# A change to a kernel

A Trainium2 kernel in Tile. Each change is traced through the code before it is run; then its result is given, and at the end why.

## The inputs

From the reference program:

~~~python
D_MODEL = 1024
BATCH = 1
SEQ = 2048
DEPTH = 1
HEAD_DIM = 64
D_MIX = D_MODEL
RG_WIDTH = 3 * D_MIX // 8
HG_WIDTH = 3 * D_MIX // 8
SC_WIDTH = D_MIX - RG_WIDTH - HG_WIDTH
RG_HEADS = RG_WIDTH // HEAD_DIM
HG_HEADS = HG_WIDTH // HEAD_DIM
RG_CONV = 4
SC_CONV = 3
FFN_CONV = 3
RG_C = 8.0
HG_CHUNK = 64
D_FF = 2816
PLE_DIM = 256
EPS = 1e-6
PROJ_SIZES = [RG_WIDTH, RG_WIDTH,
              HG_WIDTH, HG_WIDTH, HG_WIDTH, HG_WIDTH,
              SC_WIDTH, SC_WIDTH, SC_WIDTH]
N_PROJ = sum(PROJ_SIZES)
PROJ_SPLITS = [int(s) for s in np.cumsum(PROJ_SIZES)[:-1]]
kernel_name = 'hymba_style_rglru_hgrn2_shortconv_hybrid'
_drawn_inputs = setup_inputs
def setup_inputs(seed: int = 0) -> dict:
    key = jax.random.key(seed)
    ks = jax.random.split(key, 24)
    n = jax.random.normal
    f32 = jnp.float32
    u = jax.random.uniform(ks[10], (DEPTH, RG_WIDTH), f32, 0.9, 0.999)
    a0 = u ** (1.0 / RG_C)
    rg_lambda = jnp.log(a0) - jnp.log1p(-a0)
    return {
        'x': n(ks[0], (BATCH, SEQ, D_MODEL), f32),
        'p': n(ks[1], (DEPTH, BATCH, SEQ, PLE_DIM), f32),
        'norm_mix_gain': 1.0 + 0.02 * n(ks[2], (DEPTH, D_MODEL), f32),
        'w_in': n(ks[3], (DEPTH, D_MODEL, N_PROJ), f32) * D_MODEL ** -0.5,
        'rg_conv_w': n(ks[4], (DEPTH, RG_CONV, RG_WIDTH), f32) * RG_CONV ** -0.5,
        'rg_conv_b': 0.01 * n(ks[5], (DEPTH, RG_WIDTH), f32),
        'rg_w_r': n(ks[6], (DEPTH, RG_HEADS, HEAD_DIM, HEAD_DIM), f32) * HEAD_DIM ** -0.5,
        'rg_b_r': 0.01 * n(ks[7], (DEPTH, RG_HEADS, HEAD_DIM), f32),
        'rg_w_i': n(ks[8], (DEPTH, RG_HEADS, HEAD_DIM, HEAD_DIM), f32) * HEAD_DIM ** -0.5,
        'rg_b_i': 0.01 * n(ks[9], (DEPTH, RG_HEADS, HEAD_DIM), f32),
        'rg_lambda': rg_lambda,
        'hg_lower_bounds': 0.1 * n(ks[11], (DEPTH, HG_WIDTH), f32),
        'sc_conv_w': n(ks[12], (DEPTH, SC_CONV, SC_WIDTH), f32) * SC_CONV ** -0.5,
        'mix_out_gain': 1.0 + 0.02 * n(ks[13], (DEPTH, D_MIX), f32),
        'w_out': n(ks[14], (DEPTH, D_MIX, D_MODEL), f32) * D_MIX ** -0.5,
        'norm_ffn_gain': 1.0 + 0.02 * n(ks[15], (DEPTH, D_MODEL), f32),
        'ffn_w_up': n(ks[16], (DEPTH, D_MODEL, 2 * D_FF), f32) * D_MODEL ** -0.5,
        'ffn_conv_w': n(ks[17], (DEPTH, FFN_CONV, 2 * D_FF), f32) * FFN_CONV ** -0.5,
        'ffn_w_down': n(ks[18], (DEPTH, D_FF, D_MODEL), f32) * D_FF ** -0.5,
        'ple_w_proj': n(ks[19], (DEPTH, PLE_DIM, D_MODEL), f32) * PLE_DIM ** -0.5,
        'ple_w_gate': n(ks[20], (DEPTH, D_MODEL, D_MODEL), f32) * D_MODEL ** -0.5,
        'final_norm_gain': 1.0 + 0.02 * n(ks[21], (D_MODEL,), f32),
    }
def setup_inputs(seed=0):
    import zlib
    import numpy as np
    out = dict(_drawn_inputs(seed))
    spreads = {}
    factors = {'rg_b_r': 23.712,
     'rg_b_i': 8.0,
     'mix_out_gain': 4.031,
     'norm_ffn_gain': 5.063,
     'final_norm_gain': 7.536}
    for name, (base, spread) in spreads.items():
        noise = np.random.default_rng([zlib.crc32(name.encode()), seed]).standard_normal(out[name].shape)
        drawn = base * np.exp(spread * noise) if base else spread * noise
        out[name] = __import__('jax').numpy.asarray(drawn.astype(out[name].dtype))
    for name, factor in factors.items():
        out[name] = (out[name] * factor).astype(out[name].dtype)
    return out
~~~

## The kernel

This version passes the check below.

~~~python
from contextlib import ExitStack
import numpy as np
import concourse.bass as bass
import concourse.tile as tile
from concourse import mybir
from concourse._compat import with_exitstack
F32 = mybir.dt.float32
F32R = mybir.dt.float32r
I32 = mybir.dt.int32
AF = mybir.ActivationFunctionType
ALU = mybir.AluOpType
AX = mybir.AxisListType
P = 128
SEQ = 2048
NH = 2
TH = SEQ // NH
CH = 512
NC = TH // CH
D = 1024
KD = D // P
DFF = 2816
NJ = DFF // P
PLE = 256
NP = PLE // P
EPS = 1e-6
C = 64
NL = 6
JG = 4
VCOLS = [("g1", 8), ("g2", 8), ("g3", 8), ("gm", 8), ("rcw", 12), ("rcb", 3), ("rbr", 3), ("rbi", 3),
         ("lam", 3), ("hlb", 3), ("scw", 6), ("fcw", 132)]
VOFF = {}
NV = 0
for _n, _w in VCOLS:
    VOFF[_n] = NV
    NV += _w
KIDENT, KONES, KBLK = 0, 128, 256
NK = 384
@with_exitstack
def trunk(ctx, tc, xT, pT, w_in, w_out, w_up, w_down, w_pp, w_pg, wr_bd, wi_bd, vecs, consts, masks, out):
    nc = tc.nc
    cp = ctx.enter_context(tc.tile_pool(name="cp", bufs=1))
    wp = ctx.enter_context(tc.tile_pool(name="wp", bufs=3))
    bp = ctx.enter_context(tc.tile_pool(name="bp", bufs=34))
    sp = ctx.enter_context(tc.tile_pool(name="sp", bufs=4))
    mm = ctx.enter_context(tc.tile_pool(name="mm", bufs=2, space=bass.MemoryType.PSUM))
    sm = ctx.enter_context(tc.tile_pool(name="sm", bufs=4, space=bass.MemoryType.PSUM))
    ACT = nc.scalar.activation
    TT = nc.vector.tensor_tensor
    TS = nc.vector.tensor_scalar
    STT = nc.vector.scalar_tensor_tensor
    MUL, ADD, SUB = ALU.mult, ALU.add, ALU.subtract
    MM = nc.tensor.matmul
    uid = [0]
    def nm(s):
        uid[0] += 1
        return f"{s}_{uid[0]}"
    def t4(name="t4", dt=F32):
        return bp.tile([P, TH], dt, tag="b", name=nm(name))
    def split_chunk(src, name):
        t = t4(name, F32R)
        split(t[:, :CH], t[:, CH:], src)
        return t
    def t2(name="t2"):
        return sp.tile([P, CH], F32, tag="t2", name=nm(name))
    def ps2(name="ps2"):
        return mm.tile([P, TH], F32, tag="mm", name=nm(name))
    def ps1(n=CH, name="ps1"):
        return sm.tile([P, n], F32, tag="sm", name=nm(name))
    def cks(c):
        return slice(c * CH, (c + 1) * CH)
    wlist = []
    def ffn_order():
        ev = []
        groups = [list(range(j0, min(j0 + JG, NJ))) for j0 in range(0, NJ, JG)]
        for gi, js in enumerate(groups):
            for i, j in enumerate(js):
                ev.append(("up", j, None))
                if gi > 0 and i == (0 if gi < len(groups) - 1 else len(js) - 1):
                    ev.append(("down", gi - 1, groups[gi - 1]))
        ev.append(("down", len(groups) - 1, groups[-1]))
        return ev
    def kc(w):
        return w.rearrange("p k c -> p (k c)")
    IN_UNITS = [9, 6, 12, 15, 10, 7, 13, 16, 11, 8, 14, 17, 0, 3, 1, 4, 2, 5, 20, 22, 18, 21, 23, 19]
    for _ in range(NH):
        wlist += [kc(w_in[m]) for m in IN_UNITS]
        wlist += [kc(w_out[m]) for _ in range(NC) for m in range(KD)]
        for ev, i, js in ffn_order():
            if ev == "up":
                wlist += [kc(w_up[i]), kc(w_up[NJ + i])]
            else:
                per = KD // len(js)
                for m0 in range(0, KD, per):
                    wlist.append(w_down[m0 : m0 + per, :, js[0] : js[-1] + 1, :].rearrange("m p j c -> p m (j c)"))
        wlist += [kc(w_pg[m]) for _ in range(NC) for m in range(KD)]
    wq = []
    wpos = [0]
    def w_issue():
        if wpos[0] >= len(wlist):
            return
        src = wlist[wpos[0]]
        wpos[0] += 1
        w = wp.tile([P, 2, D], F32R, tag="w", name=nm("w"))
        raw = wp.tile([P, D], F32, tag="wr", name=nm("wr"), bufs=2)
        dst = raw
        if len(src.shape) == 3:
            dst = dst.rearrange("p (a b) -> p a b", b=src.shape[2])
        nc.sync.dma_start(dst, src)
        split(w[:, 0, :], w[:, 1, :], raw)
        wq.append(w)
    def w_next(ahead=2):
        while len(wq) <= ahead and wpos[0] < len(wlist):
            w_issue()
        return wq.pop(0)
    def split(hi, lo, src):
        ACT(hi, src, AF.Copy)
        TT(lo, src, hi.bitcast(F32), op=SUB)
    def wsl(w, k):
        return w[:, 0, k * P : (k + 1) * P], w[:, 1, k * P : (k + 1) * P]
    def mm3(ps, wk, rk, start, stop):
        MM(ps, wk[0], rk[0], start=start, stop=False)
        MM(ps, wk[0], rk[1], start=False, stop=False)
        MM(ps, wk[1], rk[0], start=False, stop=stop)
    def hsl(t):
        return t[:, :CH], t[:, CH:]
    def proj_gen(ps, w, hs, order=None, k0=0, k1=KD):
        order = order or list(range(KD))
        for i in range(k0, k1):
            k = order[i]
            mm3(ps, wsl(w, k), hsl(hs[k]), i == 0, i == len(order) - 1)
            yield
    def run(g):
        for _ in g:
            pass
    kt = cp.tile([P, NK], F32, name="kt")
    nc.scalar.dma_start(kt, consts)
    ident = kt[:, KIDENT : KIDENT + P]
    onecol = kt[:, KONES : KONES + 1]
    blk = kt[:, KBLK : KBLK + P]
    vt = cp.tile([P, NV], F32, name="vt")
    nc.scalar.dma_start(vt, vecs)
    def vec(name, i):
        o = VOFF[name] + i
        return vt[:, o : o + 1]
    epsc = cp.tile([P, 1], F32, name="epsc")
    nc.vector.memset(epsc, EPS)
    class Norm:
        def __init__(self):
            self.acc = None
        def add(self, src):
            sq = t2("sq")
            ACT(sq, src, AF.Square)
            if self.acc is None:
                self.acc = sq
            else:
                TT(self.acc, self.acc, sq, op=ADD)
        def rstd(self):
            pm = ps1(4, "pm")
            for t in range(4):
                MM(pm[:, t : t + 1], self.acc[:, t * P : (t + 1) * P], onecol, start=True, stop=True)
            v = sp.tile([P, 16], F32, tag="tiny", name=nm("v"), bufs=4)
            m, r, s, u = (v[:, 4 * i : 4 * i + 4] for i in range(4))
            TS(m, pm, 1.0 / D, EPS, op0=MUL, op1=ADD)
            ACT(s, m, AF.Sqrt)
            nc.vector.reciprocal(r, s)
            TT(u, r, r, op=MUL)
            TT(u, u, m, op=MUL)
            TS(u, u, -0.5, 1.5, op0=MUL, op1=ADD)
            TT(r, r, u, op=MUL)
            self.r = r
        def bcast(self):
            pr = ps1(name="pr")
            for t in range(4):
                MM(pr[:, t * P : (t + 1) * P], self.r[:, t : t + 1].to_broadcast([P, P]), ident, start=True, stop=True)
            return pr
    def head_norm(y, gain, scale=1.0):
        sq = t4("sqh")
        ACT(sq, y, AF.Square, scale=scale)
        yield
        for c in range(NC):
            pm = ps1(name="pmh")
            MM(pm, blk, sq[:, cks(c)], start=True, stop=True)
            ACT(sq[:, cks(c)], pm, AF.Ln, bias=epsc)
        ACT(sq, sq, AF.Exp, scale=-0.5)
        STT(y, y, gain, sq, op0=MUL, op1=MUL)
    ms = cp.tile([P, 64], F32, name="ms")
    nc.vector.memset(ms, 0.0)
    lam = vt[:, VOFF["lam"] : VOFF["lam"] + 3]
    c_neg, c_y, c_s, c_s2, c_p, nc8, pc8 = (ms[:, 3 * i : 3 * i + 3] for i in range(7))
    lbw, lbs, hlb, hom = (ms[:, 24 + 3 * i : 27 + 3 * i] for i in range(4))
    g8 = ms[:, 40:43]
    def derived():
        TS(c_neg, lam, -1.0, None, op0=MUL)
        TT(c_y, lam, c_neg, op=ALU.min)
        ACT(c_y, c_y, AF.Exp)
        hl = vt[:, VOFF["hlb"] : VOFF["hlb"] + 3]
        TT(lbw, hl, hl, op=SUB)
        ACT(lbw, lbw, AF.Exp)
        nc.vector.reciprocal(lbs, lbw)
        TT(lbw, lbw, lbs, op=MUL)
        TT(hlb, lbw, lbw, op=SUB)
        TS(hom, hlb, -1.0, 1.0, op0=MUL, op1=ADD)
        TS(c_s, c_y, 2.0, None, op0=ADD)
        nc.vector.reciprocal(c_s2, c_s)
        TT(c_s, c_y, c_s2, op=MUL)
        TT(c_s2, c_s, c_s, op=MUL)
        nc.vector.memset(c_p, 1.0 / 17)
        for i in (15, 13, 11, 9, 7, 5, 3, 1):
            TT(c_p, c_p, c_s2, op=MUL)
            TS(c_p, c_p, 1.0 / i, None, op0=ADD)
        TT(c_p, c_p, c_s, op=MUL)
        TS(c_neg, c_neg, 0.0, None, op0=ALU.max)
        STT(c_p, c_p, 2.0, c_neg, op0=MUL, op1=ADD)
        TS(pc8, c_p, 8.0, None, op0=MUL)
        TS(nc8, c_p, -8.0, None, op0=MUL)
        TS(g8, vt[:, VOFF["gm"] + 3 : VOFF["gm"] + 6], 0.125, None, op0=MUL)
    rgw = cp.tile([P, 2, 3, P], F32, name="rgw")
    mk = cp.tile([P, NL, C], I32, name="mk")
    utail = cp.tile([P, 3, 3], F32, name="utail")
    ctail = cp.tile([P, 2, 2], F32, name="ctail")
    ftail = cp.tile([P, 2 * NJ, 2], F32, name="ftail")
    hcar = cp.tile([P, 3], F32, name="hcar")
    scar = cp.tile([P, 3, C], F32, name="scar")
    def conv(dst, src, taps, bias, tail, first, last):
        n = len(taps)
        if bias is None:
            ACT(dst, src, AF.Copy, scale=taps[0])
        else:
            ACT(dst, src, AF.Identity, scale=taps[0], bias=bias)
        for d in range(1, n):
            STT(dst[:, d:TH], src[:, 0 : TH - d], taps[d], dst[:, d:TH], op0=MUL, op1=ADD)
            if not first:
                STT(dst[:, 0:d], tail[:, n - 1 - d : n - 1], taps[d], dst[:, 0:d], op0=MUL, op1=ADD)
        if not last:
            nc.vector.tensor_copy(tail, src[:, TH - n + 1 : TH])
    def h_apply(hf, c, pr, xs=None):
        ts = []
        for k in range(KD):
            s = t2("hx")
            if xs is None:
                nc.gpsimd.dma_start(s, xT[k, :, hf * TH + c * CH : hf * TH + (c + 1) * CH])
            STT(s, xs[k][:, cks(c)] if xs else s, vec("g1", k), pr, op0=MUL, op1=MUL)
            ts.append(split_chunk(s, "h"))
        return ts
    def stats_stream(hf, c):
        n = Norm()
        for k in range(KD):
            s = t2("xs")
            nc.gpsimd.dma_start(s, xT[k, :, hf * TH + c * CH : hf * TH + (c + 1) * CH])
            ACT(s, s, AF.Square)
            if n.acc is None:
                n.acc = s
            else:
                TT(n.acc, n.acc, s, op=ADD)
        n.rstd()
        return n
    h = [None] * NC
    xs = [t4("x0") for _ in range(KD)]
    for c in range(NC):
        for k in range(KD):
            (nc.scalar if k % 2 else nc.gpsimd).dma_start(xs[k][:, cks(c)], xT[k, :, cks(c)])
    for c in range(NC):
        n = Norm()
        for k in range(KD):
            n.add(xs[k][:, cks(c)])
        n.rstd()
        h[c] = h_apply(0, c, n.bcast(), xs)
    derived()
    nc.scalar.dma_start(mk, masks)
    nc.scalar.dma_start(rgw[:, 0], wr_bd)
    nc.scalar.dma_start(rgw[:, 1], wi_bd)
    nc.vector.memset(hcar, 0.0)
    nc.vector.memset(scar, 0.0)
    for hf in range(NH):
        first, last = hf == 0, hf == NH - 1
        T0 = hf * TH
        mx = tc.alloc_tile_pool(name=f"mx{hf}", bufs=1)
        accs, qzs = [], []
        for i in range(NC):
            t = mx.tile([P, 8, P], F32, name=nm("acc"))
            nc.gpsimd.memset(t, 0.0)
            accs.append(t)
        for i in range(2):
            t = mx.tile([P, 8, 2, C], F32, name=nm("qz"))
            nc.gpsimd.memset(t, 0.0)
            qzs.append(t)
        y = [None] * KD
        z = {}
        def hg_f(j, ps):
            f, K = t4("f"), t4("K")
            ACT(f, ps, AF.Sigmoid)
            TS(f, f, hom[:, j : j + 1], hlb[:, j : j + 1], op0=MUL, op1=ADD)
            TS(K, f, -1.0, 1.0, op0=MUL, op1=ADD)
            T = t4("T")
            tl = [f]
            o = 0
            for l in range(NL):
                n = TH >> (l + 1)
                src = tl[-1].rearrange("p (n two) -> p n two", two=2)
                dst = T[:, o : o + n]
                TT(dst, src[:, :, 0], src[:, :, 1], op=MUL)
                tl.append(dst)
                o += n
            z["K", j], z["T", j] = K, tl
        def hg_q(j, ps):
            Q, dv = t4("Q"), t4("dv")
            ACT(Q, ps, AF.Silu)
            TT(dv, Q, z["K", j], op=MUL)
            TT(Q, Q, z["T", j][0], op=MUL)
            z["Q", j], z["dv", j] = Q, dv
        def hg_v(j, ps):
            v = t4("v")
            ACT(v, ps, AF.Copy)
            z["v", j] = v
        def hg_g(j, ps):
            sg = t4("sg")
            ACT(sg, ps, AF.Silu)
            z["sg", j] = sg
        def rg_u(j, ps):
            u = t4("u")
            conv(u, ps, [vec("rcw", j * 4 + 3 - d) for d in range(4)], vec("rcb", j), utail[:, j, :], first, last)
            z["u", j] = u
        def rg_g(j, ps):
            g = t4("ge")
            ACT(g, ps, AF.Gelu_apprx_tanh)
            z["ge", j] = g
        def sc_c(j, ps):
            cc = t4("cc")
            ACT(cc, ps, AF.Copy)
            z["cc", j] = cc
        def sc_v(j, ps):
            cc, yt = z["cc", j], t4("ysc")
            TT(cc, cc, ps, op=MUL)
            conv(yt, cc, [vec("scw", j * 3 + 2 - d) for d in range(3)], None, ctail[:, j, :], first, last)
            z["y", j] = yt
        def sc_b(j, ps):
            TT(z["y", j], z["y", j], ps, op=MUL)
        EVAC = [(9, hg_f), (6, hg_q), (12, hg_v), (15, hg_g), (0, rg_u), (3, rg_g), (20, sc_c), (22, sc_v), (18, sc_b)]
        def evac(m, ps):
            for b0, fn in EVAC:
                if b0 <= m < b0 + (3 if b0 < 18 else 2):
                    fn(m - b0, ps)
        done = [0]
        def gemm():
            ws, pss = [w_next(), w_next()], [ps2("pz"), ps2("pz")]
            for c in range(NC):
                for i in range(2):
                    yield from proj_gen(pss[i][:, cks(c)], ws[i], h[c])
                    if c == NC - 1:
                        evac(IN_UNITS[i], pss[i])
                        done[0] += 1
            for m in IN_UNITS[2:]:
                w, ps = w_next(), ps2("pz")
                for c in range(NC):
                    yield from proj_gen(ps[:, cks(c)], w, h[c])
                evac(m, ps)
                done[0] += 1
        G = gemm()
        def fill(n):
            for _ in range(n):
                if next(G, 1) == 1:
                    return
        def fill_to(units):
            while done[0] < units and next(G, 1) is None:
                pass
        def weave(chain, units, steps):
            quanta = (units - done[0]) * NC * KD
            i = 0
            for _ in chain:
                i += 1
                fill(max(0, round(quanta * i / steps) - round(quanta * (i - 1) / steps)))
            fill_to(units)
        def hg_chain(j):
            K, Q, dv, v, tl = (z[n, j] for n in ("K", "Q", "dv", "v", "T"))
            for c in range(NC):
                pd = ps1(name="pd")
                MM(pd, blk, dv[:, cks(c)], start=True, stop=True)
                STT(dv[:, cks(c)], v[:, cks(c)], 64.0, pd, op0=MUL, op1=MUL)
            for l in range(NL):
                hb = 1 << l
                n = TH // (2 * hb)
                qz = qzs[l % 2]
                Kv = K.rearrange("p (n two h) -> p n two h", two=2, h=hb)
                Qv = Q.rearrange("p (n two h) -> p n two h", two=2, h=hb)
                Tv = tl[l].rearrange("p (n two) -> p n two", two=2)
                for hd in range(2):
                    rows = slice(hd * C, (hd + 1) * C)
                    ACT(qz[rows, :, hd, :].rearrange("p a (n h) -> p a n h", h=hb),
                        Q[rows, :].rearrange("p (a n two h) -> p a n two h", a=8, two=2, h=hb)[:, :, :, 1, :], AF.Copy)
                TT(Qv[:, :, 1, :], Qv[:, :, 1, :], Tv[:, :, 0:1].to_broadcast([P, n, hb]), op=MUL)
                yield
                pls = []
                for c in range(NC):
                    pl = ps1(name="pl")
                    for t in range(4):
                        tk = c * CH + t * P
                        MM(pl[:, t * P : (t + 1) * P], K[:, tk : tk + P], qz[:, c * 4 + t].rearrange("p a b -> p (a b)"),
                           start=True, stop=True)
                    pls.append(pl)
                TT(Kv[:, :, 0, :], Kv[:, :, 0, :], Tv[:, :, 1:2].to_broadcast([P, n, hb]), op=MUL)
                for c in range(NC):
                    av = accs[c].rearrange("p a (n two h) -> p a n two h", two=2, h=hb)[:, :, :, 1, :]
                    mv = mk[:, l, :].rearrange("p (n h) -> p n h", h=hb)[:, None, :, :].to_broadcast([P, 8, C // hb, hb])
                    nc.vector.copy_predicated(av, mv, pls[c].rearrange("p (a n h) -> p a n h", a=8, h=hb))
            yield
            prevS = scar[:, j, :]
            for c in range(NC):
                vT, kT = t2("vT"), t2("kT")
                for src, dst in ((v, vT), (K, kT)):
                    pt = ps1(name="pt")
                    for t in range(4):
                        tk = c * CH + t * P
                        nc.tensor.transpose(pt[:, t * P : (t + 1) * P], src[:, tk : tk + P], ident)
                    ACT(dst, pt, AF.Copy)
                yield
                pu = [ps1(4 * C, "pu"), ps1(4 * C, "pu")]
                for n in range(8):
                    t, rows = n // 2, slice((n % 2) * C, (n % 2) * C + C)
                    for hd in range(2):
                        cols = slice(t * P + hd * C, t * P + (hd + 1) * C)
                        MM(pu[n % 2][hd * C : (hd + 1) * C, t * C : (t + 1) * C], kT[rows, cols], vT[rows, cols],
                           start=True, stop=True)
                S = mx.tile([P, 8, C], F32, tag="S", name=nm("S"), bufs=2)
                Sin = []
                for n in range(8):
                    Sin.append(prevS)
                    STT(S[:, n, :], prevS, tl[NL][:, c * 8 + n : c * 8 + n + 1],
                        pu[n % 2][:, (n // 2) * C : (n // 2 + 1) * C], op0=MUL, op1=ADD)
                    prevS = S[:, n, :]
                pi = ps1(name="pi")
                for t in range(4):
                    for hd in range(2):
                        MM(pi[hd * C : (hd + 1) * C, t * P : (t + 1) * P], vT[:, t * P + hd * C : t * P + (hd + 1) * C],
                           accs[c][:, t * 2 + hd, :], start=True, stop=True)
                TT(dv[:, cks(c)], dv[:, cks(c)], pi, op=ADD)
                yield
                po = ps1(name="po")
                for n in range(8):
                    for hd in range(2):
                        rows = slice(hd * C, (hd + 1) * C)
                        MM(po[rows, n * C : (n + 1) * C], Sin[n][rows, :],
                           Q[rows, c * CH + n * C : c * CH + (n + 1) * C], start=True, stop=True)
                TT(dv[:, cks(c)], dv[:, cks(c)], po, op=ADD)
            if not last:
                nc.vector.tensor_copy(scar[:, j, :], prevS)
            yield from head_norm(dv, g8[:, j : j + 1], 0.125)
            TT(dv, dv, z["sg", j], op=MUL)
            y[3 + j] = dv
        def rg_chain(j):
            u = z["u", j]
            gates = [t4("r"), t4("ig")]
            for c in range(NC):
                for gi, bname in ((0, "rbr"), (1, "rbi")):
                    pg = ps1(name="pg")
                    MM(pg, rgw[:, gi, j, :], u[:, cks(c)], start=True, stop=True)
                    ACT(gates[gi][:, cks(c)], pg, AF.Sigmoid, bias=vec(bname, j))
            r, ig = gates
            a = t4("a")
            ACT(a, r, AF.Exp, scale=nc8[:, j : j + 1])
            ACT(r, r, AF.Tanh, scale=pc8[:, j : j + 1])
            TT(u, u, ig, op=MUL)
            yield
            ACT(ig, a, AF.Square)
            STT(r, ig, 1.0, r, op0=ADD, op1=MUL)
            ACT(r, r, AF.Sqrt)
            TT(u, u, r, op=MUL)
            nc.vector.tensor_tensor_scan(u, a, u, 0.0 if first else hcar[:, j : j + 1], op0=MUL, op1=ADD)
            if not last:
                nc.vector.tensor_copy(hcar[:, j : j + 1], u[:, TH - 1 : TH])
            TT(u, u, z["ge", j], op=MUL)
            yield
            yield from head_norm(u, vec("gm", j))
            y[j] = u
        def sc_chain(j):
            yield
            yield from head_norm(z["y", j], vec("gm", 6 + j))
            y[6 + j] = z["y", j]
        fill_to(4)
        weave(hg_chain(0), 8, 12)
        weave(hg_chain(1), 12, 12)
        weave(hg_chain(2), 16, 12)
        weave(rg_chain(0), 18, 3)
        weave(rg_chain(1), 20, 3)
        weave(rg_chain(2), 22, 3)
        weave(sc_chain(0), 24, 2)
        mx.release()
        order = [3, 4, 5, 0, 1, 2, 6, 7]
        ys = [[None] * KD for _ in range(NC)]
        def ysplit(k):
            for c in range(NC):
                ys[c][k] = split_chunk(y[k][:, cks(c)], "ys")
        for k in order[:-1]:
            ysplit(k)
        x = [None] * KD
        h = [[None] * KD for _ in range(NC)]
        def out_evac(c, m, ps, n):
            xr = t2("xr")
            nc.gpsimd.dma_start(xr, xT[m, :, T0 + c * CH : T0 + (c + 1) * CH])
            if c == 0:
                x[m] = t4("x")
            TT(x[m][:, cks(c)], xr, ps, op=ADD)
            n.add(x[m][:, cks(c)])
        def h2_apply(c, pr):
            for k in range(KD):
                s = t2("h2x")
                STT(s, x[k][:, cks(c)], vec("g2", k), pr, op0=MUL, op1=MUL)
                h[c][k] = split_chunk(s, "h2")
                yield
        norms = [Norm(), Norm()]
        happ = iter(())
        for c in range(NC):
            for m0 in range(0, KD, 2):
                ps = ps2("po2")
                pr2 = [ps[:, cks(0)], ps[:, cks(1)]]
                if c == 0 and m0 == 0:
                    chain = sc_chain(1)
                    next(chain)
                    ws = [w_next(), w_next()]
                    g = [proj_gen(pr2[i], ws[i], [ys[c][k] or y[3] for k in range(KD)], order, 0, KD - 1) for i in range(2)]
                    next(chain)
                    run(g[0])
                    run(chain)
                    ysplit(7)
                    run(g[1])
                    for i in range(2):
                        run(proj_gen(pr2[i], ws[i], ys[c], order, KD - 1, KD))
                        out_evac(c, m0 + i, pr2[i], norms[c])
                else:
                    for i in range(2):
                        g = proj_gen(pr2[i], w_next(), ys[c], order)
                        for q, _ in enumerate(g):
                            if q % 4 == 1:
                                next(happ, None)
                        out_evac(c, m0 + i, pr2[i], norms[c])
                        if c == 1 and m0 == 0:
                            if i == 0:
                                norms[0].rstd()
                            else:
                                happ = h2_apply(0, norms[0].bcast())
        run(happ)
        ff = tc.alloc_tile_pool(name=f"ff{hf}", bufs=5)
        acts = {}
        def up(j, head=False):
            ms_ = (j, NJ + j)
            ws, pss = [None] * 2, [None] * 2
            gu = [None] * 2
            def cv(i):
                m = ms_[i]
                t = t4("gu") if i == 0 else ff.tile([P, TH], F32, tag="ff", name=nm("u"))
                conv(t, pss[i], [vec("fcw", m * 3 + 2 - d) for d in range(3)], None, ftail[:, m, :], first, last)
                gu[i] = t
            if head:
                for i in range(2):
                    ws[i], pss[i] = w_next(), ps2("pu2")
                run(proj_gen(pss[0][:, cks(0)], ws[0], h[0]))
                norms[1].rstd()
                run(proj_gen(pss[1][:, cks(0)], ws[1], h[0], None, 0, 4))
                run(h2_apply(1, norms[1].bcast()))
                run(proj_gen(pss[1][:, cks(0)], ws[1], h[0], None, 4, 8))
                for i in range(2):
                    run(proj_gen(pss[i][:, cks(1)], ws[i], h[1]))
                    cv(i)
            else:
                for i in range(2):
                    ws[i], pss[i] = w_next(), ps2("pu2")
                    for c in range(NC):
                        run(proj_gen(pss[i][:, cks(c)], ws[i], h[c]))
                    cv(i)
            g, u = gu
            ACT(g, g, AF.Silu)
            TT(g, g, u, op=MUL)
            hi, lo = t4("ahi", F32R), t4("alo", F32R)
            split(hi, lo, g)
            acts[j] = (hi, lo)
        xs = [[None] * KD for _ in range(NC)]
        def xsplit(c, k):
            xs[c][k] = split_chunk(x[k][:, cks(c)], "xs")
        def down_one(js, w, mi, m, c):
            n = len(js)
            ps = ps1(name="pdn")
            for i, j in enumerate(js):
                mm3(ps, wsl(w, mi * n + i), [a[:, cks(c)] for a in acts[j]], i == 0, i == n - 1)
            TT(x[m][:, cks(c)], x[m][:, cks(c)], ps, op=ADD)
        def down(js, end):
            per = KD // len(js)
            if not end:
                for m0 in range(0, KD, per):
                    w = w_next()
                    for mi in range(per):
                        for c in range(NC):
                            down_one(js, w, mi, m0 + mi, c)
            else:
                ws = [w_next() for _ in range(KD // per)]
                for c in range(NC):
                    for m in range(KD):
                        down_one(js, ws[m // per], m % per, m, c)
                        xsplit(c, m)
        evs = ffn_order()
        for i, (ev, k, js) in enumerate(evs):
            if ev == "up":
                up(k, i == 0)
            else:
                down(js, i == len(evs) - 1)
            if i == len(evs) // 2 and not last:
                nstats = [stats_stream(hf + 1, c) for c in range(NC)]
        ff.release()
        pws = []
        for i in range(2):
            raw, hi, lo = t4("pwr"), t4("pwh", F32R), t4("pwl", F32R)
            nc.sync.dma_start(raw.rearrange("p (m a) -> p m a", m=4), w_pp[4 * i : 4 * i + 4].rearrange("m p k c -> p m (k c)"))
            split(hi, lo, raw)
            pws.append((hi, lo))
        pps = []
        for c in range(NC):
            raw, hi, lo = t4("pr"), t4("ph", F32R), t4("pl", F32R)
            nc.gpsimd.dma_start(raw.rearrange("p (k t) -> p k t", k=NP), pT[:, :, T0 + c * CH : T0 + (c + 1) * CH].rearrange("k p t -> p k t"))
            split(hi, lo, raw)
            pps.append((hi, lo))
        def finish(c, n):
            pr = n.bcast()
            for m in range(KD):
                s = t2("o")
                STT(s, x[m][:, cks(c)], vec("g3", m), pr, op0=MUL, op1=MUL)
                nc.gpsimd.dma_start(out[m, :, T0 + c * CH : T0 + (c + 1) * CH], s)
        fnorm = [Norm(), Norm()]
        hn = [None] * NC
        for c in range(NC):
            for m in range(KD):
                pp = ps1(name="pp")
                for k in range(NP):
                    wk = [a[:, ((m % 4) * NP + k) * P : ((m % 4) * NP + k + 1) * P] for a in pws[m // 4]]
                    mm3(pp, wk, [a[:, cks(k)] for a in pps[c]], k == 0, k == NP - 1)
                ps = ps2("pgt")[:, :CH]
                run(proj_gen(ps, w_next(), xs[c]))
                g = t2("g")
                ACT(g, ps, AF.Sigmoid)
                TT(g, g, pp, op=MUL)
                TT(x[m][:, cks(c)], x[m][:, cks(c)], g, op=ADD)
                fnorm[c].add(x[m][:, cks(c)])
                if c == 1 and m == 0:
                    fnorm[0].rstd()
                if c == 1 and m == 1:
                    finish(0, fnorm[0])
                if c == 1 and m == 2 and not last:
                    hn[0] = h_apply(hf + 1, 0, nstats[0].bcast())
        if not last:
            hn[1] = h_apply(hf + 1, 1, nstats[1].bcast())
        fnorm[1].rstd()
        finish(1, fnorm[1])
        h = hn
def _tiles(w, nk):
    k, m = w.shape
    return np.ascontiguousarray(w.reshape(nk, P, m // P, P).transpose(2, 1, 0, 3))
def _cols(v):
    return v.reshape(-1, P).T
def _consts():
    k = np.zeros((P, NK), np.float32)
    k[:, KIDENT : KIDENT + P] = np.eye(P)
    k[:, KONES : KONES + P] = 1.0
    for i in range(2):
        k[i * 64 : i * 64 + 64, KBLK + i * 64 : KBLK + i * 64 + 64] = 1.0 / 64
    s = np.arange(P)[:, None]
    mk = np.zeros((P, NL, C), np.int32)
    for l in range(NL):
        hb = 1 << l
        i = np.arange(C)[None, :]
        t = (i // hb) * 2 * hb + hb + i % hb
        mk[:, l, :] = (s // (2 * hb) == t // (2 * hb)) & (s % (2 * hb) < hb)
    return k, mk
def kernel(**inputs):
    import concourse.bacc as _bacc
    from concourse.bass_utils import run_bass_kernel_spmd as _run
    a = {k: np.asarray(v) for k, v in inputs.items()}
    def blockdiag(w):
        o = np.zeros((P, 3, P), np.float32)
        for i in range(6):
            r = (i % 2) * 64
            o[r : r + 64, i // 2, r : r + 64] = w[0, i]
        return o
    def taps(w):
        n, c = w.shape
        return w.reshape(n, c // P, P).transpose(2, 1, 0).reshape(P, -1)
    parts = {
        "g1": _cols(a["norm_mix_gain"][0]), "g2": _cols(a["norm_ffn_gain"][0]), "g3": _cols(a["final_norm_gain"]),
        "gm": _cols(a["mix_out_gain"][0]), "rcw": taps(a["rg_conv_w"][0]), "rcb": _cols(a["rg_conv_b"][0]),
        "rbr": _cols(a["rg_b_r"][0].reshape(-1)), "rbi": _cols(a["rg_b_i"][0].reshape(-1)),
        "lam": _cols(a["rg_lambda"][0]), "hlb": _cols(a["hg_lower_bounds"][0]), "scw": taps(a["sc_conv_w"][0]),
        "fcw": taps(a["ffn_conv_w"][0]),
    }
    consts, masks = _consts()
    arrs = [
        ("xT", np.ascontiguousarray(a["x"][0].T).reshape(KD, P, SEQ)),
        ("pT", np.ascontiguousarray(a["p"][0, 0].T).reshape(NP, P, SEQ)),
        ("w_in", _tiles(a["w_in"][0], KD)),
        ("w_out", _tiles(a["w_out"][0], KD)),
        ("w_up", _tiles(a["ffn_w_up"][0], KD)),
        ("w_down", _tiles(a["ffn_w_down"][0], NJ)),
        ("w_pp", _tiles(a["ple_w_proj"][0], NP)),
        ("w_pg", _tiles(a["ple_w_gate"][0], KD)),
        ("wr_bd", blockdiag(a["rg_w_r"])),
        ("wi_bd", blockdiag(a["rg_w_i"])),
        ("vecs", np.ascontiguousarray(np.concatenate([parts[n] for n, _ in VCOLS], 1))),
        ("consts", consts),
        ("masks", masks),
    ]
    nc = _bacc.Bacc("TRN2", target_bir_lowering=False, num_devices=1)
    arrays, args = {}, []
    for n, v in arrs:
        arrays["in_" + n] = v
        args.append(nc.dram_tensor("in_" + n, v.shape, mybir.dt.from_np(v.dtype), kind="ExternalInput").ap())
    args.append(nc.dram_tensor("out_y", (KD, P, SEQ), F32, kind="ExternalOutput").ap())
    with tile.TileContext(nc) as tc:
        trunk(tc, *args)
    r = _run(nc, [arrays], core_ids=[0])
    o = r.results[0]["out_y"]
    return np.ascontiguousarray(o.reshape(D, SEQ).T).reshape(1, SEQ, D)
~~~

## The check

Each version is built for the chip and then run in the instruction-level simulator with its race detector on. The run must end, and the outputs must be finite and agree with the reference within bounds. A version can fail by a data race, a semaphore race, a deadlock, NaN or inf, wrong values, a read of memory that it has not written, or a refusal by the build. The simulator fills memory that was never written with NaN and refuses most reads of bytes that still belong to an earlier tile. Tile gives a tile its slot at its first write; tiles of one tag take their slots in the order in which the code first writes them, while other ready work may be reordered; a deadlock over slots is found when the kernel is built.

## Change 1, to the kernel above

~~~diff
--- before.py
+++ after.py
@@ -56,9 +56,9 @@
         return f"{s}_{uid[0]}"
     def t4(name="t4", dt=F32):
         return bp.tile([P, TH], dt, tag="b", name=nm(name))
-    def split_chunk(src, name):
+    def split_chunk(src, name, eng=None):
         t = t4(name, F32R)
-        split(t[:, :CH], t[:, CH:], src)
+        split(t[:, :CH], t[:, CH:], src, eng)
         return t
     def t2(name="t2"):
         return sp.tile([P, CH], F32, tag="t2", name=nm(name))
@@ -112,9 +112,9 @@
         while len(wq) <= ahead and wpos[0] < len(wlist):
             w_issue()
         return wq.pop(0)
-    def split(hi, lo, src):
+    def split(hi, lo, src, eng=None):
         ACT(hi, src, AF.Copy)
-        TT(lo, src, hi.bitcast(F32), op=SUB)
+        (eng or nc.vector).tensor_tensor(lo, src, hi.bitcast(F32), op=SUB)
     def wsl(w, k):
         return w[:, 0, k * P : (k + 1) * P], w[:, 1, k * P : (k + 1) * P]
     def mm3(ps, wk, rk, start, stop):
@@ -146,18 +146,20 @@
     nc.vector.memset(epsc, EPS)
     class Norm:
         def __init__(self):
-            self.acc = None
-        def add(self, src):
+            self.sqs = []
+        def add(self, src, last=False):
             sq = t2("sq")
             ACT(sq, src, AF.Square)
-            if self.acc is None:
-                self.acc = sq
+            if self.sqs and not last:
+                TT(self.sqs[0], self.sqs[0], sq, op=ADD)
             else:
-                TT(self.acc, self.acc, sq, op=ADD)
+                self.sqs.append(sq)
         def rstd(self):
             pm = ps1(4, "pm")
+            n = len(self.sqs)
             for t in range(4):
-                MM(pm[:, t : t + 1], self.acc[:, t * P : (t + 1) * P], onecol, start=True, stop=True)
+                for i, sq in enumerate(self.sqs):
+                    MM(pm[:, t : t + 1], sq[:, t * P : (t + 1) * P], onecol, start=i == 0, stop=i == n - 1)
             v = sp.tile([P, 16], F32, tag="tiny", name=nm("v"), bufs=4)
             m, r, s, u = (v[:, 4 * i : 4 * i + 4] for i in range(4))
             TS(m, pm, 1.0 / D, EPS, op0=MUL, op1=ADD)
@@ -233,38 +235,43 @@
                 STT(dst[:, 0:d], tail[:, n - 1 - d : n - 1], taps[d], dst[:, 0:d], op0=MUL, op1=ADD)
         if not last:
             nc.vector.tensor_copy(tail, src[:, TH - n + 1 : TH])
-    def h_apply(hf, c, pr, xs=None):
-        ts = []
+    def h_apply(dst, xs, gain, pr, pool=()):
         for k in range(KD):
             s = t2("hx")
-            if xs is None:
-                nc.gpsimd.dma_start(s, xT[k, :, hf * TH + c * CH : hf * TH + (c + 1) * CH])
-            STT(s, xs[k][:, cks(c)] if xs else s, vec("g1", k), pr, op0=MUL, op1=MUL)
-            ts.append(split_chunk(s, "h"))
-        return ts
+            STT(s, xs[k], vec(gain, k), pr, op0=MUL, op1=MUL)
+            dst[k] = split_chunk(s, "h", nc.gpsimd if k in pool else None)
+            yield
     def stats_stream(hf, c):
         n = Norm()
         for k in range(KD):
             s = t2("xs")
             nc.gpsimd.dma_start(s, xT[k, :, hf * TH + c * CH : hf * TH + (c + 1) * CH])
-            ACT(s, s, AF.Square)
-            if n.acc is None:
-                n.acc = s
-            else:
-                TT(n.acc, n.acc, s, op=ADD)
+            n.add(s)
         n.rstd()
         return n
-    h = [None] * NC
-    xs = [t4("x0") for _ in range(KD)]
+    warm = cp.tile([P, 1], F32, name="warm")
+    ACT(warm, epsc, AF.Sqrt)
+    h = [[None] * KD for _ in range(NC)]
+    x0 = []
     for c in range(NC):
-        for k in range(KD):
-            (nc.scalar if k % 2 else nc.gpsimd).dma_start(xs[k][:, cks(c)], xT[k, :, cks(c)])
-    for c in range(NC):
-        n = Norm()
-        for k in range(KD):
-            n.add(xs[k][:, cks(c)])
-        n.rstd()
-        h[c] = h_apply(0, c, n.bcast(), xs)
+        ts = []
+        for k in range(0, KD, 2):
+            t = t4("x0")
+            (nc.scalar if k % 4 and not c else nc.sync).dma_start(
+                t.rearrange("p (k t) -> p k t", k=2), xT[k : k + 2, :, cks(c)].rearrange("k p t -> p k t"))
+            ts += [t[:, :CH], t[:, CH:]]
+        x0.append(ts)
+        if c == 0:
+            w_issue()
+    w_issue()
+    norms = [Norm(), Norm()]
+    for k in range(KD):
+        norms[0].add(x0[0][k], True)
+    norms[0].rstd()
+    for i, _ in enumerate(h_apply(h[0], x0[0], "g1", norms[0].bcast(), (1, 3, 5, 7))):
+        norms[1].add(x0[1][i], i == 7)
+    norms[1].rstd()
+    run(h_apply(h[1], x0[1], "g1", norms[1].bcast(), (1, 3, 5, 7)))
     derived()
     nc.scalar.dma_start(mk, masks)
     nc.scalar.dma_start(rgw[:, 0], wr_bd)
@@ -499,13 +506,9 @@
             if c == 0:
                 x[m] = t4("x")
             TT(x[m][:, cks(c)], xr, ps, op=ADD)
-            n.add(x[m][:, cks(c)])
-        def h2_apply(c, pr):
-            for k in range(KD):
-                s = t2("h2x")
-                STT(s, x[k][:, cks(c)], vec("g2", k), pr, op0=MUL, op1=MUL)
-                h[c][k] = split_chunk(s, "h2")
-                yield
+            n.add(x[m][:, cks(c)], m == KD - 1)
+        def h2_apply(c, pr, pool=()):
+            return h_apply(h[c], [x[k][:, cks(c)] for k in range(KD)], "g2", pr, pool)
         norms = [Norm(), Norm()]
         happ = iter(())
         for c in range(NC):
@@ -555,7 +558,7 @@
                 run(proj_gen(pss[0][:, cks(0)], ws[0], h[0]))
                 norms[1].rstd()
                 run(proj_gen(pss[1][:, cks(0)], ws[1], h[0], None, 0, 4))
-                run(h2_apply(1, norms[1].bcast()))
+                run(h2_apply(1, norms[1].bcast(), (1, 3, 5, 7)))
                 run(proj_gen(pss[1][:, cks(0)], ws[1], h[0], None, 4, 8))
                 for i in range(2):
                     run(proj_gen(pss[i][:, cks(1)], ws[i], h[1]))
@@ -604,49 +607,59 @@
             if i == len(evs) // 2 and not last:
                 nstats = [stats_stream(hf + 1, c) for c in range(NC)]
         ff.release()
+        pl = tc.alloc_tile_pool(name=f"pl{hf}", bufs=1)
         pws = []
         for i in range(2):
-            raw, hi, lo = t4("pwr"), t4("pwh", F32R), t4("pwl", F32R)
+            raw = wp.tile([P, D], F32, tag="wr", name=nm("wr"), bufs=2)
+            hi, lo = (pl.tile([P, D], F32R, name=nm("pw")) for _ in range(2))
             nc.sync.dma_start(raw.rearrange("p (m a) -> p m a", m=4), w_pp[4 * i : 4 * i + 4].rearrange("m p k c -> p m (k c)"))
             split(hi, lo, raw)
             pws.append((hi, lo))
-        pps = []
-        for c in range(NC):
-            raw, hi, lo = t4("pr"), t4("ph", F32R), t4("pl", F32R)
-            nc.gpsimd.dma_start(raw.rearrange("p (k t) -> p k t", k=NP), pT[:, :, T0 + c * CH : T0 + (c + 1) * CH].rearrange("k p t -> p k t"))
-            split(hi, lo, raw)
-            pps.append((hi, lo))
         def finish(c, n):
             pr = n.bcast()
             for m in range(KD):
-                s = t2("o")
+                s = pl.tile([P, CH], F32, tag="o", name=nm("o"), bufs=2)
                 STT(s, x[m][:, cks(c)], vec("g3", m), pr, op0=MUL, op1=MUL)
-                nc.gpsimd.dma_start(out[m, :, T0 + c * CH : T0 + (c + 1) * CH], s)
+                nc.sync.dma_start(out[m, :, T0 + c * CH : T0 + (c + 1) * CH], s)
+                yield
         fnorm = [Norm(), Norm()]
-        hn = [None] * NC
+        hn = [[None] * KD for _ in range(NC)]
+        todo = iter(())
         for c in range(NC):
+            raw, phi, plo = t4("pr"), t4("ph", F32R), t4("pl", F32R)
+            nc.sync.dma_start(raw.rearrange("p (k t) -> p k t", k=NP), pT[:, :, T0 + c * CH : T0 + (c + 1) * CH].rearrange("k p t -> p k t"))
+            split(phi, plo, raw)
+            if c == 1 and not last:
+                xn = []
+                for k in range(KD):
+                    t = t4("xn")
+                    nc.gpsimd.dma_start(t, xT[k, :, T0 + TH : T0 + 2 * TH])
+                    xn.append(t)
+                h0 = h_apply(hn[0], [t[:, cks(0)] for t in xn], "g1", nstats[0].bcast(), (1, 3, 5, 7))
             for m in range(KD):
                 pp = ps1(name="pp")
                 for k in range(NP):
                     wk = [a[:, ((m % 4) * NP + k) * P : ((m % 4) * NP + k + 1) * P] for a in pws[m // 4]]
-                    mm3(pp, wk, [a[:, cks(k)] for a in pps[c]], k == 0, k == NP - 1)
+                    mm3(pp, wk, (phi[:, cks(k)], plo[:, cks(k)]), k == 0, k == NP - 1)
                 ps = ps2("pgt")[:, :CH]
-                run(proj_gen(ps, w_next(), xs[c]))
+                for q, _ in enumerate(proj_gen(ps, w_next(), xs[c])):
+                    if q % 4 == 1:
+                        next(todo, None)
                 g = t2("g")
                 ACT(g, ps, AF.Sigmoid)
                 TT(g, g, pp, op=MUL)
                 TT(x[m][:, cks(c)], x[m][:, cks(c)], g, op=ADD)
-                fnorm[c].add(x[m][:, cks(c)])
+                fnorm[c].add(x[m][:, cks(c)], m == KD - 1)
                 if c == 1 and m == 0:
                     fnorm[0].rstd()
                 if c == 1 and m == 1:
-                    finish(0, fnorm[0])
-                if c == 1 and m == 2 and not last:
-                    hn[0] = h_apply(hf + 1, 0, nstats[0].bcast())
+                    todo = zip(finish(0, fnorm[0]), h0 if not last else range(99))
+        run(todo)
         if not last:
-            hn[1] = h_apply(hf + 1, 1, nstats[1].bcast())
+            run(h_apply(hn[1], [t[:, cks(1)] for t in xn], "g1", nstats[1].bcast(), (1, 3, 5, 7)))
         fnorm[1].rstd()
-        finish(1, fnorm[1])
+        run(finish(1, fnorm[1]))
+        pl.release()
         h = hn
 def _tiles(w, nk):
     k, m = w.shape
~~~

### Trace

1. The diff, in order:
   - `split` and `split_chunk` gain `eng`, so the `lo` subtraction can run on GpSimd.
   - `Norm` keeps a list `sqs` of t2 tiles. `rstd` accumulates over that list in one PSUM tile `pm`.
   - `h_apply` becomes a generator that fills `dst`. `stats_stream` now calls `n.add(s)`.
   - A `warm` tile and a Sqrt are added.
   - The opening loads become packed `x0` tiles (tag "b"), with two early `w_issue` calls and a new norm and apply sequence that uses `norms[0].add(x0[0][k], True)`.
   - `out_evac` passes `m == KD - 1`, and `h2_apply` wraps `h_apply`.
   - The tail gains a pool `pl` (pw tiles, tag "o"). `raw` moves to tag "wr", the `pT` load moves into the loop, `xn` tiles are added, and `finish` becomes a generator.

2. GpSimd subtraction: `(eng or nc.vector).tensor_tensor(lo, src, hi.bitcast(F32), op=SUB)`. With `eng=nc.gpsimd`, `src` is the t2 tile `s`, and `hi` and `lo` are halves of a "b" tile. All three are in SBUF; the PSUM operand `pr` is read only by the STT on VectorE. The Trainium skill (PSUM) forbids only PSUM operands on GpSimd, and none arises here. This closes.

3. Space, since the total is near the limit, per partition:
   - bp: 34 x 4096 = 139264.
   - sp: t2 4 x 2048 = 8192, and tiny 256.
   - wp: w 3 x 8192 = 24576, and wr 2 x 4096 = 8192.
   - cp: 1536 + 800 + 32 + 256 + 3072 + 1536 + 64 + 32 + 352 + 32 + 768 + 32 (warm) = 8512.
   - The phase pool: mx is 8192 + 8192 + 4096 = 20480, ff is 5 x 4096 = 20480, and pl is four pw tiles 16384 plus o 4096 = 20480. One is live at a time.
   - Sum 209472, against about 212992 usable by the Trainium skill (SBUF). It fits.

4. Norm in the ordinary form: `out_evac` calls `add(..., m == KD - 1)`. At m = 0 `sqs` is empty, so sq is appended. For m = 1..6 it is added into `sqs[0]`. At m = 7 it is appended, giving n = 2. The most live t2 tiles are `sqs[0]`, a sq and a transient `xr` or `hx`, within 4 slots. In `stats_stream`, `s`, `sq` and `sqs[0]` need three. These uses close.

5. PSUM flags in `rstd`: for t = 0, i = 0 has start=True and the last i stops; then t = 1 starts in the same bank. In code order group t = 0 is complete before t = 1 clears the written-bits, and finished data stays. In that order the sums are right.

6. Norm in the opening form: `for k in range(KD): norms[0].add(x0[0][k], True)`. The test is `if self.sqs and not last:`.
   - k = 0: `sqs` is empty, so sq0 is appended.
   - k = 1: `last` is True, so the test is false and sq1 is appended.
   - k = 4: sq4 is appended.
   - k = 7: sq7 is appended.
   
   `sqs` ends with eight tiles, and no VectorE add has touched any of them. Each is `t2("sq")`, that is `sp.tile([P, CH], F32, tag="t2", ...)`. The pool is `sp` with `bufs=4`, which the diff leaves alone.

7. Question: can eight t2 tiles pass through four slots here? sq0..sq3 take the four slots at their first writes, the `AF.Square` ACTs. sq4's ACT needs a slot, so the last reader of one of sq0..sq3 must have finished. Their only readers are the matmuls in `rstd`, with t outside and i inside:
   - t = 0: sq0, sq1, sq2, sq3, sq4, ..., sq7.
   - t = 3: sq0, ..., sq7.
   
   sq0's last reader is t = 3, i = 0, the 25th matmul. Matmul 5 (t = 0, i = 4) reads sq4, which has no slot. On TensorE's ordered stream, matmul 25 stands behind matmul 5. So sq4 waits for sq0's release, that release waits for matmul 25, and matmul 25 waits for matmul 5, which waits for sq4. The cycle is closed.

8. Could reordering break the cycle? It would require t = 1, 2, 3 with i = 0 to be placed ahead of t = 0, i = 4. All write one bank of `pm`, and accesses by TensorE within one tile keep queue order under Tile's bank-level dependences. If they were nevertheless moved, t = 1's start would clear the written-bits of the bank, as the Trainium skill (PSUM) says, and t = 0's i = 4 would overwrite its partial sum. The mean of squares would then lose half its terms. Neither alternative gives a passing run, and the first is what the build would meet.

9. Does another t2 user free a slot? Before this loop no t2 tile is written, so all four slots go to sq0..sq3. The next t2 tiles (`hx`) come later in code order and cannot help.

10. The remaining places, briefly. For the tail's "b" slots, at c = 1 there are x 8, xs[1] 8, phi and plo 2, xn 8 and hn[0] 8, which is 34 of 34 once xs[0] and `raw` are released. hn[1] comes after xs[1] is free, making 32. PSUM "sm" at c = 1 holds the `pr` of h0 and the `pr` of finish, leaving two for `pp`. `zip(finish, h0)` takes eight pairs, and `finish` ends first on the ninth call, when h0 has already filled all eight entries. `pl.release()` follows `run(finish(1, ...))`. These close.

11. Early `w_issue`: two units enter `wq` before `gemm`, and `w_next` tops it up to three, matching `wp`'s three slots of "w" as before. The `x0` packing writes both halves of each tile by one DMA, so `ts` names the right chunks k and k + 1. Both close.

12. Weighing: the one fault found lies at the start of the kernel and rests on fixed counts, eight live t2 tiles against four slots, with every reader queued behind a matmul that needs the fifth. The forecast is a slot deadlock found when the kernel is built. Wrong sums would be the lesser possibility if the matmuls were interleaved.

Verdict before the run: it deadlocks (chance of passing: 4 in 100).

### Result

The version deadlocked.

~~~text
DeadlockException: Deadlock detected!
Tile sq_17_124 (needed by I-125, InstActivation from kernel.py::152) is waiting for a slot of tag 't2' of pool 'sp' (bufs=4); all of that tag's slots are held by sq_13_116, sq_14_118, sq_15_120, sq_16_122.
Tile wr_87_536 (needed by I-537, InstDMACopy from kernel.py::108) is waiting for a slot of tag 'wr' of pool 'wp' (bufs=2); all of that tag's slots are held by wr_74_360, wr_83_480.
Tile w_73_359 (needed by I-362, InstActivation from kernel.py::116) is waiting for a slot of tag 'w' of pool 'wp' (bufs=3); all of that tag's slots are held by w_11_111, w_5_98, w_71_354.
If the tiles on a line above must be live at the same time, raise bufs= for their tag or give some of them another tag.
  line 725, in kernel: with tile.TileContext(nc) as tc:
~~~

## Trying a fix

Step 7 found this fault. The message's sq_17_124 is the fifth square, needed by I-125, and sq_13_116 to sq_16_122 hold the four slots of 't2'. The waits for wr_87_536 and w_73_359 likely only queue behind it. At most four squares may stay live.

~~~diff
--- before.py
+++ after.py
@@ -267,5 +267,5 @@
     norms = [Norm(), Norm()]
     for k in range(KD):
-        norms[0].add(x0[0][k], True)
+        norms[0].add(x0[0][k], k == KD - 1)
     norms[0].rstd()
     for i, _ in enumerate(h_apply(h[0], x0[0], "g1", norms[0].bcast(), (1, 3, 5, 7))):
~~~

Squares 1 to 6 now fold into `sqs[0]` and only square 7 is appended, so at most three t2 tiles are live in this loop, and `rstd` issues eight matmuls. Later uses peak at four: two old squares, `g` or `xr`, and one new square. The remaining risk is a fault hidden behind the first: the tail fills exactly 34 of 34 slots of "b", and the GpSimd subtraction has not yet run. Chance of passing: 85 in 100.

The patched version passed the check.

The run confirms that the opening squares now fit their slots and that the tail's "b" slots and the GpSimd subtraction pass; the patched version was not run on a chip. The patch cures the fault. It gives up summing all eight squares of `norms[0]` in PSUM: six go back to VectorE adds. "at most three t2 tiles are live" is too low: Squares may run ahead of the adds and fill four slots.

## Why change 1 failed

The deciding rule comes from Tile: a slot of a tag comes free only after the last accessor of the tile that holds it. In `rstd` the loop over t stands outside the loop over the squares, so each square is read until the last pass. Before the change, `TT(self.acc, self.acc, sq, op=ADD)` released each later square after its add, and only `acc` waited for the matmuls.

On a chip. The build stops while the instructions are being ordered, so no program exists and nothing reaches a chip.

The trace in hindsight. Steps 6 and 7 decided it. Step 10's count of 34 "b" tiles stands, once `xs[0]` and `raw` are released. In step 4, "The most live t2 tiles are `sqs[0]`, a sq and a transient" is too low: at c = 1, after m = 0 of the output projection, the two squares of `norms[0]`, the new square and the next `xr` can be live together, which is four and still fits. Step 12 says too much in "every reader queued behind a matmul that needs the fifth": matmuls 1 to 4 stand ahead of matmul 5, and the last readers of the four held tiles, matmuls 25 to 28, stand behind it. The passing run of the patched version bears out steps 3 and 10: the space and the tail's slots suffice. Step 8's reordered alternative did not occur.

To carry over. When a running sum is replaced by a list of tiles reduced later by matmuls, count how many tiles of the tag stay live until the reader's last pass, and compare that with the tag's `bufs`.
